# A change to a kernel

A Trainium2 kernel in Tile for eight cores. Each change is traced through the code before it is run; then its result is given, and at the end why.

## The inputs

From the reference program:

~~~python
D_MODEL = 1024
BATCH = 1
SEQ = 2048
DEPTH = 1
CHUNK = 64
MIX_WIDTH = D_MODEL
POOL_WIDTH = MIX_WIDTH // 2
POOL_WINDOWS = (2, 4, 8, 16)
POOL_GROUPS = len(POOL_WINDOWS)
POOL_GROUP_DIM = POOL_WIDTH // POOL_GROUPS
DN_WIDTH = MIX_WIDTH - POOL_WIDTH
DN_HEADS = 4
DN_HEAD_DIM = DN_WIDTH // DN_HEADS
CONV_K = 4
IN_COLS = POOL_WIDTH + 4 * DN_WIDTH + 2 * DN_HEADS
MEM_LEN = 256
XA_HEADS = 4
XA_HEAD_DIM = D_MODEL // XA_HEADS
D_FF = 4 * D_MODEL
EPS = 1e-6
kernel_name = "hymba_pool_gdn_memxattn_layer"
_drawn_inputs = setup_float32
def setup_float32(seed: int = 0) -> dict:
    key = jax.random.key(0)
    ks = jax.random.split(key, 24)
    def nrm(k, shape, scale):
        return jax.random.normal(k, shape, jnp.float32) * scale
    def gain(k, shape):
        return 1.0 + 0.05 * jax.random.normal(k, shape, jnp.float32)
    L = DEPTH
    return {
        "x": nrm(ks[0], (BATCH, SEQ, D_MODEL), 1.0),
        "mem": nrm(ks[1], (BATCH, MEM_LEN, D_MODEL), 1.0),
        "norm_mix_g": gain(ks[2], (L, D_MODEL)),
        "w_in": nrm(ks[3], (L, D_MODEL, IN_COLS), D_MODEL ** -0.5),
        "w_pool": nrm(ks[4], (L, POOL_GROUPS, POOL_GROUP_DIM, POOL_GROUP_DIM), POOL_GROUP_DIM ** -0.5),
        "pool_scale": gain(ks[5], (L, POOL_WIDTH)),
        "conv_w": nrm(ks[6], (L, CONV_K, 3 * DN_WIDTH), CONV_K ** -0.5),
        "a_log": jnp.log(jax.random.uniform(ks[7], (L, DN_HEADS), jnp.float32, 1.0, 16.0)),
        "dt_bias": 0.5 + 0.1 * jax.random.normal(ks[8], (L, DN_HEADS), jnp.float32),
        "dn_out_norm_g": gain(ks[9], (L, DN_HEAD_DIM)),
        "w_out": nrm(ks[10], (L, MIX_WIDTH, D_MODEL), MIX_WIDTH ** -0.5),
        "norm_xattn_g": gain(ks[11], (L, D_MODEL)),
        "mem_norm_g": gain(ks[12], (L, D_MODEL)),
        "w_xq": nrm(ks[13], (L, D_MODEL, D_MODEL), D_MODEL ** -0.5),
        "w_xk": nrm(ks[14], (L, D_MODEL, D_MODEL), D_MODEL ** -0.5),
        "w_xv": nrm(ks[15], (L, D_MODEL, D_MODEL), D_MODEL ** -0.5),
        "w_xo": nrm(ks[16], (L, D_MODEL, D_MODEL), D_MODEL ** -0.5),
        "norm_mlp_g": gain(ks[17], (L, D_MODEL)),
        "w_up": nrm(ks[18], (L, D_MODEL, D_FF), D_MODEL ** -0.5),
        "w_down": nrm(ks[19], (L, D_FF, D_MODEL), D_FF ** -0.5),
        "final_norm_g": gain(ks[20], (D_MODEL,)),
    }
def setup_float32(seed=0):
    import zlib
    import numpy as np
    out = dict(_drawn_inputs(seed))
    spreads = {}
    factors = {'dt_bias': 8.0,
     'dn_out_norm_g': 3.243,
     'norm_xattn_g': 8.0,
     'mem_norm_g': 8.0,
     'norm_mlp_g': 6.526}
    for name, (base, spread) in spreads.items():
        noise = np.random.default_rng([zlib.crc32(name.encode()), seed]).standard_normal(out[name].shape)
        drawn = base * np.exp(spread * noise) if base else spread * noise
        out[name] = __import__('jax').numpy.asarray(drawn.astype(out[name].dtype))
    for name, factor in factors.items():
        out[name] = (out[name] * factor).astype(out[name].dtype)
    return out
def setup_inputs():
    return {k: jnp.asarray(v).astype(jnp.bfloat16) for k, v in setup_float32(0).items()}
~~~

## The kernel

This version passes the check below. Parts that the changes do not touch are left out, as marked.

~~~python
import math
from collections import deque
from contextlib import ExitStack
import concourse.bass as bass
from concourse import mybir
from concourse.libnrt import PhysicalAddress, get_dma_mask_from_physical, logical_to_physical_core_id
AF = mybir.ActivationFunctionType
ALU = mybir.AluOpType
AX = mybir.AxisListType
BF = mybir.dt.bfloat16
F32 = mybir.dt.float32
HF = mybir.dt.float16
P = 128
NCORES = 8
ROWS = 256
HALO = 16
D = 1024
EPS = 1e-6
# ... lines 19 to 39 left out
class Kernel:
# ... lines 41 to 48 left out
    def ps(self, shape, dtype=F32, tag="mm", bufs=None):
        return self.pp.tile(shape, dtype, tag=tag, name=tag, bufs=bufs or (6 if tag == "mm" else 2))
    def copy(self, out, in_, eng=None):
        if eng is None:
            self.rr ^= 1
            eng = "v" if self.rr else "s"
        if eng == "v":
# ... lines 56 to 58 left out
    def rstd_from(self, out, ss, scale, eps_tile, bias=0.0):
        n = ss.shape[0]
        t = self.np.tile([P, ss.shape[1]], F32, name="lnt", tag="lnt%d" % ss.shape[1])
        self.act(t[:n], ss, AF.Ln, bias=eps_tile[:n], scale=scale)
        self.act(out, t[:n], AF.Exp, scale=-0.5)
    def silu_exp(self, x, shape):
        e = self.sp.tile(shape, F32, name="esig", tag="esig", bufs=2)
        self.act(e[:], x, AF.Exp, scale=-1.0)
        self.act(e[:], e[:], AF.Ln, bias=1.0)
# ... lines 68 to 122 left out
    def bcast_load(self, name, n, pool=None, eng=None):
# ... lines 124 to 126 left out
        (eng or self.nc.gpsimd).dma_start(t[:], src.to_broadcast([P, n]))
        return t
    def load_inputs(self):
        nc, ins = self.nc, self.ins
        x = ins["x"]
        self.xt = self.ap.tile([P, 2, D], BF, name="xt")
        self.xh = self.ap.tile([HALO, D], BF, name="xh", tag="zs")
# ... lines 134 to 137 left out
        hs = ((self.pid_s + 7) % 8) * ROWS + (ROWS - HALO)
        rows = lambda i: nc.sync.dma_start(self.xt[:, i, :], x[0, bass.ds(self.pid_s * ROWS + i * P, P), :])
        rows(0)
        nc.sync.dma_start(self.xh[:], x[0, bass.ds(hs, HALO), :])
        rows(1)
        self.w_k = self.load_w("w_in", 1024, 512)
        nc.sync.dma_start(self.w_ba[:], ins["w_in"][0][:, 2560:2568].rearrange("(k p) n -> p k n", p=P))
        self.dtb = self.bcast_load("dt_bias", 4, eng=nc.sync)
        self.alog = self.bcast_load("a_log", 4, eng=nc.sync)
# ... lines 147 to 150 left out
        self.mem = self.ap.tile([P, 2, D], BF, name="mem", tag="mA")
# ... lines 152 to 160 left out
        self.g_xa = self.ap.tile([P, D], BF, name="g_xa")
        nc.sync.dma_start(self.g_xa[:], ins["norm_xattn_g"][0:1, :].to_broadcast([P, D]))
        self.w_pool = self.cp.tile([P, 4, P], BF, name="w_pool")
        nc.sync.dma_start(self.w_pool[:], ins["w_pool"][0].rearrange("g c d -> c g d"))
    def consts(self):
# ... lines 166 to 168 left out
        self.eps = f("eps", [P, 1], F32)
# ... lines 170 to 175 left out
        vec.memset(self.eps[:], EPS)
# ... lines 177 to 184 left out
        vec.tensor_scalar(self.notfirst[:], self.oh[:, 0:1], -1.0, 1.0, ALU.mult, ALU.add)
        cwh = f("cwh", [56, P], HF)
        self.rc = f("rc", [P, HALO], F32)
        vec.tensor_copy(cwh[:], self.cw[:])
        def select(name, dt, op, pattern, base, mult, src=None):
# ... lines 190 to 194 left out
        self.pw = cp.tile([P, HALO], F32, name="pw")
        pool.iota(self.pw[:], pattern=[[1, HALO]], base=1, channel_multiplier=0,
# ... lines 197 to 199 left out
        self.m_str = select("m_str", HF, ALU.is_gt, [[1, P]], 0, -1)
        self.m1 = f("m1", [P, P], HF)
        pool.memset(self.m1[:], 0.0)
        v = self.m1[:].rearrange("p (m s) -> p m s", s=2)
        o = self.onesb[:].rearrange("p (m s) -> p m s", s=2)
        pool.affine_select(out=v[:, :, 1:2], in_=o[:, :, 1:2], compare_op=ALU.is_equal, fill=0.0,
                           base=0, pattern=[[-2, 64], [0, 1]], channel_multiplier=1)
        self.negb, self.mlev = negb, {}
        for b in LEVELS:
            self.mlev[b] = f("mlev%d" % b, [P, 64], HF)
        for b in LEVELS:
            self.level_mask(b)
        pt = self.ps([P, 56], HF, tag="tp")
        nc.tensor.transpose(pt[:], cwh[:], self.ident[:56, :56])
        self.cwT = f("cwT", [P, 56], F32)
        vec.tensor_copy(self.cwT[:], pt[:])
        vec.reciprocal(self.rc[:], self.pw[:])
        self.diag = self.ap.tile([P, 8, 4, P], HF, name="diag", tag="big")
        self.diag_q = self.ap.tile([P, 4, 4, P], HF, name="diag_q")
        self.m_inc = cp.tile([P, P], HF, name="m_inc")
        pool.affine_select(out=self.m_inc[:], in_=self.onesb[:], compare_op=ALU.is_ge, fill=0.0,
                           base=0, pattern=[[1, P]], channel_multiplier=-1)
    def level_mask(self, b):
        m = 64 // b
        v = self.mlev[b][:].rearrange("p (m e) -> p m e", e=b)
        o = self.negb[:, 0:64].rearrange("p (m e) -> p m e", e=b)
        sel = self.nc.gpsimd.affine_select
        sel(out=v, in_=o, compare_op=ALU.is_ge, fill=0.0, base=-b, pattern=[[-2 * b, m], [0, b]], channel_multiplier=1)
        sel(out=v, in_=v, compare_op=ALU.is_ge, fill=0.0, base=2 * b - 1, pattern=[[2 * b, m], [0, b]],
            channel_multiplier=-1)
    def taps(self, t, j):
        return self.diag_q[:, t, j, :] if t < 4 else self.diag[:, t - 4, j, :]
    def make_diag(self, t, eng=None):
        for j in range(4):
            c = j * 12 + t
            if eng is self.nc.scalar:
                eng.activation(self.taps(t, j), self.ident[:], AF.Copy, scale=self.cwT[:, c:c + 1])
            else:
                (eng or self.nc.gpsimd).tensor_scalar(self.taps(t, j), self.ident[:], self.cwT[:, c:c + 1], None,
                                                      ALU.mult)
    def late_consts(self):
        nc, cp = self.nc, self.cp
        self.cnt = cp.tile([P, 4, HALO], F32, name="cnt")
        for g, w in enumerate((2, 4, 8, 16)):
            t = cp.tile([P, HALO], F32, name="cn%d" % g)
            nc.gpsimd.tensor_scalar(t[:], self.rc[:], 1.0 / w, -1.0 / w, ALU.max, ALU.add)
            nc.gpsimd.tensor_scalar(self.cnt[:, g, :], t[:], self.oh[:, 0:1], 1.0 / w, ALU.mult, ALU.add)
    def late_gains(self):
        nc, cp = self.nc, self.cp
        gh = cp.tile([13, P], HF, name="gh")
        nc.vector.tensor_copy(gh[:], self.gains[:])
        return gh
    def gains_T(self, gh):
        nc = self.nc
        pt = self.ps([P, 13], HF, tag="tp")
        nc.tensor.transpose(pt[:], gh[:], self.ident[:13, :13])
        gT = self.cp.tile([P, 13], F32, name="gT")
        self.gmT, self.psT, self.goT = gT[:, 0:8], gT[:, 8:12], gT[:, 12:13]
        return lambda: nc.vector.tensor_copy(gT[:], pt[:])
    def sumsq(self, src, n=P, eng="s", cols=D):
        nc = self.nc
        ss = self.np.tile([P, 1], F32, name="ss", tag="ss", bufs=6)
        junk = self.np.tile([P, D], BF, name="junk", tag="junk" + eng, bufs=1)
        if eng == "s":
            nc.scalar.activation(junk[:n, :cols], src, AF.Square, accum_out=ss[:n])
        else:
            nc.vector.tensor_tensor_reduce(out=junk[:n, :cols], in0=src, in1=src, scale=1.0, scalar=0.0,
                                           op0=ALU.mult, op1=ALU.add, accum_out=ss[:n])
        return ss
    def transposes(self, src, n=P, cut=4, tag="tp"):
        pts = [self.ps([P, hi - lo, n], HF, tag=tag) for lo, hi in ((0, cut), (cut, 8))]
        for k in range(8):
            out = pts[0][:, k, :] if k < cut else pts[1][:, k - cut, :]
            self.nc.tensor.transpose(out, src[:n, k * P:(k + 1) * P], self.ident[:n, :n])
        return pts
    def norm_in(self):
        nc, npool = self.nc, self.np
        self.hT = hT = self.ap.tile([P, 8, HALO + ROWS], HF, name="hT")
        x0, x1 = self.xt[:, 0, :], self.xt[:, 1, :]
        small = lambda: npool.tile([P, 1], F32, name="rs", tag="rs", bufs=8)
# ... lines 280 to 311 stand in the diff
        for _ in range(n):
            self.nc.tensor.matmul(t[:, 0:P], lhsT=self.onesb[:], rhs=self.onesb[:], start=True, stop=True)
    def gain_copy(self, out, pts, gT):
        nc = self.nc
        for k in range(3):
            nc.scalar.activation(out[:, k, :], pts[0][:, k, :], AF.Copy, scale=gT[:, k:k + 1])
        nc.vector.tensor_tensor(out[:, 3:8, :], pts[1][:], bc(gT[:, 3:8], [P, 5, P]), ALU.mult)
    def proj_ba(self):
        nc, hT = self.nc, self.hT
        pb = self.ps([P, 2, 8])
        for i in range(2):
            for k in range(8):
                nc.tensor.matmul(pb[:, i, :], lhsT=hT[:, k, HALO + i * P:HALO + (i + 1) * P], rhs=self.w_ba[:, k, :],
                                 start=(k == 0), stop=(k == 7))
        self.ba = self.ap.tile([P, 2, 8], F32, name="ba")
        nc.vector.tensor_copy(self.ba[:], pb[:])
    def fill(self, n=1):
        for _ in range(n):
            if self.pend:
                self.pend()
                self.pend = None
            if self.units:
                pe, self.pend = self.units.popleft()
                pe()
    def flush(self):
        while self.units or self.pend:
            self.fill()
    def unit(self, pe, ev=None):
        self.units.append((pe, ev))
    def proj_mm(self, w, h, halo=4):
        pr = self.ps([P, halo + ROWS])
        for k in range(8):
# ... lines 344 to 349 stand in the diff
            for j in range(4):
                self.nc.tensor.matmul(pc[:, u, :], lhsT=self.taps(t0 + hp * 2 + u, j),
                                      rhs=raw[:, u, 1 + j:1 + j + ROWS], start=(j == 0), stop=(j == 3))
        return pc
    def raw_tile(self):
        return self.sp.tile([P, 2, 4 + ROWS], HF, name="raw", tag="raw", bufs=4)
    def proj_units(self, name):
        w, t0 = {"q": (self.w_q, 0), "v": (self.w_v, 8)}[name]
        if name == "q":
            dst = self.cs[name] = self.ap.tile([P, 4, ROWS], HF, name="c_q")
        raws, st = {}, {}
        def proj(h):
            def pe():
                if h % 2 == 0:
                    raws[h // 2] = self.raw_tile()
                st[h] = self.proj_mm(w, h)
            def ev():
                self.copy(raws[h // 2][:, h % 2, :], st[h][:], "s")
            return pe, ev
        def conv(hp):
            def pe():
                st["c", hp] = self.conv_mm(raws[hp], t0, hp)
            def ev():
                self.act(dst[:, hp * 2:hp * 2 + 2, :], st["c", hp][:], AF.Silu)
            return pe, ev
        def conv_rows(c):
            def pe():
                pc = st["c", c] = self.ps([P, 4, P])
                for h in range(4):
                    for j in range(4):
                        lo = 1 + j + c * P
                        self.nc.tensor.matmul(pc[:, h, :], lhsT=raws[h // 2][:, h % 2, lo:lo + P],
                                              rhs=self.taps(t0 + h, j), start=(j == 0), stop=(j == 3))
            def ev():
                self.act(self.vk2[:, c, :, 0, :], st["c", c][:], AF.Silu)
            return pe, ev
        cv = conv if name == "q" else conv_rows
        return [proj(0), proj(1), proj(2), cv(0), proj(3), None, cv(1)]
    def zero_x(self, levels):
        for li in levels:
            for c in range(2):
                x = self.X[li, c][:].bitcast(F32).rearrange("p h (m s e) -> p (h m) s e", s=2, e=LEVELS[li] // 2)
                self.nc.gpsimd.memset(x[:, :, 1, :], 0.0)
    def k_path(self):
        nc, sp = self.nc, self.sp
        for t_ in (6, 7):
            self.make_diag(t_)
        self.X = {(li, c): sp.tile([P, 4, P], HF, name="X", tag="X%d%d" % (li, c), bufs=1)
                  for li in range(6) for c in range(2)}
        self.late_consts()
        self.zero_x(range(2))
        self.make_diag(5, nc.vector)
        gh = self.late_gains()
        self.units, self.pend = deque(), None
        self.cs, self.hat = {}, {}
        self.vk2 = self.ap.tile([P, 2, 4, 2, P], HF, name="vk2")
        ck = self.ap.tile([P, 4, ROWS], HF, name="c_k")
        kh = self.ap.tile([P, 4, ROWS], HF, name="h_k")
        raws = [self.raw_tile() for _ in range(2)]
        g = self.ap.tile([P, 2, 4], F32, name="g")
        self.beta = beta = self.ap.tile([P, 2, 4], F32, name="beta")
        t = lambda n, s=(P, 2, 4), d=F32: sp.tile(list(s), d, name=n, bufs=1)
        t1, t2, t3, ea = t("t1"), t("t2"), t("t3"), t("ea", (P, 4))
        def ev_raw(h, pr):
            self.copy(raws[h // 2][:, h % 2, :], pr[:], "sv"[h // 2])
        def silu_k(hp, pc):
            sl = slice(hp * 2, hp * 2 + 2)
            e = self.silu_exp(pc[:], [P, 2, ROWS])
            def mul():
                nc.vector.tensor_tensor(ck[:, sl, :], pc[:], e[:], ALU.mult)
                sq = sp.tile([P, 2, ROWS], BF, name="sq", tag="sq", bufs=2)
                nc.vector.tensor_tensor(sq[:], ck[:, sl, :], ck[:, sl, :], ALU.mult)
                return sq
            return mul
        def norm_k(hp, sq):
            sl = slice(hp * 2, hp * 2 + 2)
            pq = self.ps([P, 2, ROWS])
            nc.tensor.matmul(pq[:], lhsT=self.onesb[:], rhs=sq[:], start=True, stop=True)
            ln = sp.tile([P, 2, ROWS], F32, name="lnq", tag="lnq", bufs=1)
            self.act(ln[:], pq[:], AF.Ln, bias=self.eps[:])
# ... lines 430 to 437 stand in the diff
        g_copy = self.gains_T(gh)
        p2 = self.proj_mm(self.w_k, 2)
        self.copy(raws[0][:, 1, :], p1[:], "v")
        b8, a8 = self.ba[:, :, 0:4], self.ba[:, :, 4:8]
        nc.vector.tensor_tensor(t2[:], a8, mid(self.dtb[:], 2), ALU.add)
        self.act(t1[:], b8, AF.Exp, scale=-1.0)
        self.act(ea[:], self.alog[:], AF.Exp)
        nc.scalar.activation(t3[:], t2[:], AF.Abs)
        self.act(t3[:], t3[:], AF.Exp, scale=-1.0)
        self.act(t3[:], t3[:], AF.Ln, bias=1.0)
        nc.vector.tensor_scalar(t1[:], t1[:], 1.0, None, ALU.add)
        nc.vector.reciprocal(beta[:], t1[:])
        nc.vector.scalar_tensor_tensor(t2[:], t2[:], 0.0, t3[:], ALU.max, ALU.add)
        nc.vector.scalar_tensor_tensor(g[:], t2[:], -1.0, mid(ea[:], 2), ALU.mult, ALU.mult)
        gh16 = t("gh16", (P, 2, 4), HF)
        nc.vector.tensor_scalar(gh16[:], g[:], -30000.0, None, ALU.max)
        gts, self.DTb = [], []
        for c in range(2):
            gt = sp.tile([P, 4, P], HF, name="gt", tag="gt%d" % c, bufs=1)
            gts.append(gt)
            (nc.gpsimd if c else nc.vector).tensor_tensor(gt[:], mid(self.ut[:], 4), bc(gh16[:, c, :], [P, 4, P]),
                                                          ALU.mult)
        for c in range(2):
            dtb = self.ap.tile([P, 4, P], HF, name="dtb%d" % c)
            nc.gpsimd.tensor_tensor(dtb[:], mid(self.m_str[:], 4), bc(beta[:, c, :], [P, 4, P]), ALU.mult)
            self.DTb.append(dtb)
        for t_ in (10, 11):
            self.make_diag(t_)
        self.zero_x(range(2, 6))
        vu, qu, pu = self.proj_units("v"), self.proj_units("q"), self.pool_units()
        self.zs = self.ap.tile([P, 2, 512], HF, name="zs")
        order = [pu[0], pu[1], vu[0], vu[1], vu[2], vu[4], vu[3], vu[6], pu[2], pu[3],
                 qu[0], qu[1], qu[2], qu[4]]
        self.q_conv = [qu[3], qu[6]]
        self.units.extend(order)
        z0 = {}
        def z0_mm(half):
            z0[0] = self.z_mm(0, half, z0.get(0))
        self.unit(lambda: z0_mm(0))
        self.unit(lambda: z0_mm(1), lambda: self.act(self.zs[:, 0, :], z0[0][:], AF.Silu))
        c0 = self.conv_mm(raws[0], 4, 0)
        ev_raw(2, p2)
        mul0 = silu_k(0, c0)
        p3 = self.proj_mm(self.w_k, 3)
        self.copy(raws[1][:, 1, :], p3[:], "v")
        pg = self.ps([P, 3, 8])
        for m, lt in enumerate((self.ut, self.sl, self.onesb)):
            nc.tensor.matmul(pg[:, m], lhsT=lt[:], rhs=gh16[:].rearrange("p c h -> p (c h)"), start=True, stop=True)
        self.dt, self.egb = [], []
        def decay(c):
            pd = self.ps([P, 4, P])
            nc.tensor.matmul(pd[:], lhsT=self.sl[:], rhs=gts[c][:], start=True, stop=True)
            d = self.ap.tile([P, 4, P], HF, name="dt%d" % c)
            self.act(d[:], pd[:], AF.Exp)
            self.dt.append(d)
        decay(0)
        sq0 = mul0()
        c1 = self.conv_mm(raws[1], 4, 1)
        mul1 = silu_k(1, c1)
        decay(1)
        self.fill()
        fin0 = norm_k(0, sq0)
        dtb1 = [sp.tile([P, 4, P], HF, name="dtb1", tag="T%d" % c, bufs=1) for c in range(2)]
        def dtb(c):
            nc.vector.tensor_tensor(self.DTb[c][:], self.dt[c][:], self.DTb[c][:], ALU.mult)
            nc.vector.tensor_tensor(dtb1[c][:], self.DTb[c][:], mid(self.m1[:], 4), ALU.mult)
        g_copy()
        for t_ in (8, 9):
            self.make_diag(t_, nc.vector)
        sq1 = mul1()
        self.fill()
        dtb(0)
        fin0()
        dtb(1)
        self.fill()
        fin1 = norm_k(1, sq1)
        self.window(3, nc.gpsimd)
        fin1()
        self.fill(2)
        self.hat["k"] = kh
# ... lines 518 to 535 left out
    def solve(self):
# ... lines 537 to 571 left out
        for li, b in enumerate(LEVELS):
# ... lines 573 to 586 left out
            for c in C:
                if b < 64:
# ... lines 589 to 596 left out
                    else:
                        nc.vector.tensor_tensor(half(T[c], 0), half(T[c], 0), comp(pt[c]), ALU.add)
# ... lines 599 to 606 left out
                else:
                    nc.vector.tensor_tensor(half(U[c], 1), half(U[c], 1), comp(pu[c]), ALU.add)
# ... lines 609 to 623 left out
    def transitions(self):
# ... lines 625 to 644 left out
        A = apool.tile([P, 4, P], HF, name="A0")
        AT = [apool.tile([P, 4, P], HF, name="AT%d" % c) for c in C]
# ... lines 647 to 665 left out
        p1 = mm4(lambda h: A[:, h, :], lambda h: AT[1][:, h, :])
        p2 = mm4(lambda h: AT[1][:, h, :], lambda h: B[0][:, h, :])
        for v in range(2):
            nc.scalar.copy(self.mine[:, :, v, 0:P], p1[:])
        halves = lambda t: t[:].rearrange("p h (v e) -> p h v e", v=2)
        nc.vector.tensor_tensor(self.mine[:, :, :, P:192], halves(p2), halves(B[1]), ALU.add)
    def broadcast(self, pairs):
        with self.tc.collective(replica_groups=GROUPS, shared_outs=[e for e, _ in pairs], sems=len(pairs)) as cc:
            incs = [cc.remote_dma_broadcast_einops(e, m, remote_sem=sem, repeat="R p f -> S p R f")
                    for sem, (e, m) in zip(cc.sems, pairs)]
            for sem, inc, (e, _) in zip(cc.sems, incs, pairs):
                cc.wait_inc(sem, inc, acquire=[e])
    def exchange(self):
        nc, sp, apool, hT = self.nc, self.sp, self.ap, self.hT
# ... lines 680 to 697 left out
    def beside(self):
# ... lines 699 to 704 left out
        self.hat["q"] = apool.tile([P, 4, ROWS], HF, name="h_q")
        self.act_set(EXPLN)
        self.pq, self.sqs = [], []
        for hp in range(2):
            s2 = cq[:, hp * 2:hp * 2 + 2, :]
            sq = sp.tile([P, 2, ROWS], BF, name="sq", tag="sq", bufs=2)
# ... lines 711 to 730 left out
        for r in range(1, 7):
            c = nc.tensor.matmul(pS[:, r, :], lhsT=ab[:, r, 0:P], rhs=S[:, r, :], start=True, stop=True)
            c = nc.vector.tensor_tensor(S[:, r + 1, :], pS[:, r, :], ab[:, r, P:192], ALU.add)
# ... lines 734 to 737 left out
    def q_sums(self):
        for sq in self.sqs:
            p = self.ps([P, 2, ROWS])
            self.nc.tensor.matmul(p[:], lhsT=self.onesb[:], rhs=sq[:], start=True, stop=True)
            self.pq.append(p)
    def q_norm(self, hp):
        nc, sp = self.nc, self.sp
        cq, qh = self.cs["q"], self.hat["q"]
        ln = sp.tile([P, 2, ROWS], F32, name="lnq", tag="lnq", bufs=1)
        self.act(ln[:], self.pq[hp][:], AF.Ln, bias=self.eps[:])
        rb = sp.tile([P, 2, ROWS], HF, name="rb", tag=("rb", "u1")[hp], bufs=1)
        self.act(rb[:], ln[:], AF.Exp, scale=-0.5, bias=self.nb[:])
# ... lines 750 to 752 left out
    def z_mm(self, i, half=None, pz=None):
        pz = pz or self.ps([P, 512])
        for k in range(8) if half is None else range(half * 4, half * 4 + 4):
            self.nc.tensor.matmul(pz[:], lhsT=self.hT[:, k, HALO + i * P:HALO + (i + 1) * P],
                                  rhs=self.w_z[:, k, :], start=(k == 0), stop=(k == 7))
        return pz
    def pool_units(self):
        self.pool_u = {}
        self.pooled = self.ap.tile([P, 4, ROWS], HF, name="pooled")
        st = {}
        def unit(g):
            def pe():
                st[g] = self.proj_mm(self.w_pl, g, HALO)
            def ev():
                u = self.sp.tile([P, HALO + ROWS], F32, name="pu", tag="gt%d" % g if g < 2 else "pu%d" % g, bufs=1)
# ... lines 768 to 771 left out
    def window(self, g, e):
        sp, W, w = self.sp, HALO + ROWS, 2 << g
        src, step = self.pool_u[g], 1
        while step < w:
            nx = sp.tile([P, W], F32, name="pw", tag="pw")
            lo = 2 * step - 1
            e.tensor_tensor(nx[:, lo:W], src[:, lo:W], src[:, lo - step:W - step], ALU.add)
            src, step = nx, 2 * step
        u, pooled = self.pool_u[g], self.pooled
        f = sp.tile([P, HALO], F32, name="pf", tag="pf")
        e.tensor_tensor(f[:], src[:, HALO:2 * HALO], self.cnt[:, g, :], ALU.mult)
        e.tensor_tensor(pooled[:, g, 0:HALO], f[:], u[:, HALO:2 * HALO], ALU.subtract)
        if e is self.nc.vector:
            e.scalar_tensor_tensor(pooled[:, g, HALO:ROWS], src[:, 2 * HALO:W], 1.0 / w, u[:, 2 * HALO:W],
                                   ALU.mult, ALU.subtract)
        else:
            e.tensor_scalar(src[:, 2 * HALO:W], src[:, 2 * HALO:W], 1.0 / w, None, ALU.mult)
            e.tensor_tensor(pooled[:, g, HALO:ROWS], src[:, 2 * HALO:W], u[:, 2 * HALO:W], ALU.subtract)
# ... lines 790 to 815 left out
    def mem_stats(self):
# ... lines 817 to 819 left out
        for i in range(2):
            junk = self.np.tile([P, D], BF, name="junk", tag="junks", bufs=1)
            nc.scalar.activation(junk[:], self.mem[:, i, :], AF.Square, accum_out=self.mss[:, i:i + 1])
    def mem_rstd(self):
        self.rstd_from(self.mrs[:], self.mss[:], 1.0 / D, self.eps)
    def mem_scale(self):
        self.mhn = []
        for i in range(2):
            t = self.np.tile([P, D], HF, name="hn", tag="hn")
            self.nc.vector.tensor_scalar(t[:], self.mem[:, i, :], self.mrs[:, i:i + 1], None, ALU.mult)
            self.mhn.append(t)
    def mem_T(self, i):
        if i == 0:
            self.mT = self.ap.tile([P, 8, ROWS], HF, name="mT", tag="mA")
        pts = self.transposes(self.mhn[i])
        out = self.mT[:, :, i * P:(i + 1) * P]
        self.nc.vector.tensor_tensor(out[:, 0:4, :], pts[0][:], bc(self.gmT[:, 0:4], [P, 4, P]), ALU.mult)
        self.nc.vector.tensor_tensor(out[:, 4:8, :], pts[1][:], bc(self.gmT[:, 4:8], [P, 4, P]), ALU.mult)
    def mem_k(self, half, eng=None):
# ... lines 839 to 844 left out
        if half:
            self.copy(self.kvmine[:, 0:256], self.pk[:], eng)
# ... lines 847 to 858 left out
    def pool_out(self):
        nc = self.nc
        self.yT = self.keep.tile([P, 8, ROWS], HF, name="yT")
        banks = []
        for u in range(2):
            pm = self.ps([P, 2, ROWS])
# ... lines 865 to 879 left out
    def scan(self):
        nc, sp = self.nc, self.sp
        C, H = (0, 1), range(4)
        self.hx = self.keep.tile([P, 2, D], F32, name="hx")
# ... lines 884 to 907 left out
        self.rstd_from(ro[0][:], so[0][:], 1.0 / P, self.eps)
        for h in H:
            nc.scalar.activation(scr[1][:], po[1][:, h, :], AF.Square, accum_out=so[1][:, h:h + 1])
        self.rstd_from(ro[1][:], so[1][:], 1.0 / P, self.eps)
        self.norms = [RowNorm(self, i, fast=not i) for i in C]
        na, nb = self.norms
        self.nT = self.keep.tile([P, 8, ROWS], HF, name="nT")
# ... lines 915 to 937 left out
        na.add(0, self.wph[0, 0], self.xt[:, 0, :])
        self.wout(0, 1, 1)
        na.add(1, self.wph[0, 1], self.xt[:, 0, :])
# ... lines 941 to 944 left out
        for j in range(2):
            nb.add(j, self.wph[1, j], self.xt[:, 1, :])
        nb.scale(self.g_xa)
    def to_root(self, cc, sems, r0, n, y, every, bounds):
        nc, tc = self.nc, self.tc
        o = self.out[0].rearrange("(r t) (q d) -> q t r d", t=ROWS, q=P // n)[:, r0:r0 + n]
        pieces = list(zip(bounds, bounds[1:]))
        for arm in tc.SwitchCoreId([ENG.Pool]):
# ... lines 953 to 958 left out
            for sem, e, (lo, hi) in zip(sems, every, pieces):
                if rank:
                    cc.remote_dma(e[:, rank - 1, :], y[(lo, hi)][:], remote_sem=sem, pid=pa.pnc,
# ... lines 962 to 964 left out
        for e, (lo, hi) in zip(every, pieces):
            last = r0 + n == ROWS
            own = y[(lo, hi)][:]
            (nc.scalar if last else nc.sync).dma_start(
                o[:, :, 0, lo:hi] if n < P else o[0, :, 0, lo:hi], own)
            for q in range(P // n):
                (nc.scalar if last and q % 2 else nc.sync).dma_start(o[q, :, 1:, lo:hi], e[q * n:(q + 1) * n])
    def tail(self):
# ... lines 973 to 976 left out
        g_ml = self.bcast_load("norm_mlp_g", D, apool, nc.sync)
        g_fi = self.bcast_load("final_norm_g", D, apool, nc.sync)
        w_up = [self.load_w("w_up", j * 512, 512, pool=self.lw if j % 3 == 0 else None, after=sent)
                for j in range(8)]
        w_dn = [self.load_w("w_down", 0, D, k0=4 * j, nk=4, pool=self.lw if j % 3 == 0 else None) for j in range(8)]
        h = self.hx
        R = [slice(i * P, (i + 1) * P) for i in range(2)]
        new = lambda name, dt=HF, tag=None: apool.tile([P, 8, ROWS], dt, name=name, tag=tag or name)
# ... lines 985 to 993 left out
        def scores(i, hps=(0, 1)):
# ... lines 995 to 998 left out
            for hp in hps:
# ... lines 1000 to 1008 left out
                for u in range(2):
                    hh = hp * 2 + u
                    self.act(pr[:, hh, :], p[:, u, :], AF.Exp, scale=1.0 / 16.0, bias=mx[:, hh:hh + 1],
                             accum_out=sm[:, hh:hh + 1])
        def soft(i):
            pr, sm, _ = pS[i]
# ... lines 1015 to 1038 left out
        def xo(i, j, ks=range(8)):
# ... lines 1040 to 1044 left out
            if 7 in ks:
                self.norms[i].add(j, ph)
# ... lines 1047 to 1071 left out
        aT = apool.tile([P, 32, ROWS], BF, name="aT")
# ... lines 1073 to 1084 left out
        for r0, n in ((128, 64), (192, 32), (224, 32)):
            q, w = P // n, D // (P // n)
# ... lines 1087 to 1094 left out
            nc.vector.tensor_reduce(part[:], self.ident[:].rearrange("p (a m) -> p m a", a=q), axis=AX.X, op=ALU.add)
# ... lines 1096 to 1106 left out
        for m in range(12, 32, 2):
            up(range(m, m + 2), slice(0, ROWS))
        batches = ((0, 128, (0, 512, 1024), (0, 512, 1024)), (128, 64, (0, 512), (0, 512)),
                   (192, 32, (0, 256), (0, 256)), (224, 32, (0, 256), (0, 256)))
        every = [[apool.tile([P, NCORES - 1, hi - lo], BF, name="every%d_%d" % (r0, lo)) for lo, hi in zip(b, b[1:])]
                 for r0, _, _, b in batches]
# ... lines 1113 to 1117 left out
        with self.tc.collective(replica_groups=GROUPS, shared_outs=[e[:] for e in flat], sems=len(flat) + 1) as cc:
            passed = cc.remote_sem_update_broadcast(cc.sems[-1]).ins.remote_sem_inc()
            free = deque(cc.sems)
            for (r0, n, steps, bounds), ev in zip(batches, every):
                sems = [free.popleft() for _ in ev]
                nrm = na if n == P else BatchNorm(self, r0, n, hb[r0], fold[n], g_fq[n])
                nrm.start(len(steps) - 1)
                q, w = P // n, D // (P // n)
                for j, (lo, hi) in enumerate(zip(steps, steps[1:])):
                    pd = self.ps([P, hi - lo])
                    for k in range(32):
                        for u in range(q):
                            nc.tensor.matmul(pd[u * n:(u + 1) * n, :], lhsT=aT[:, k, r0:r0 + n],
                                             rhs=w_dn[k // 4][:, k % 4, u * w + lo:u * w + hi],
                                             start=(k == 0), stop=(k == 31))
                        if k * (hi - lo) >= 3300 and late:
                            late.popleft()()
                    nrm.add_cols(j, lo, hi, pd)
# ... lines 1136 to 1141 left out
class BatchNorm:
    def __init__(self, kern, r0, n, h, fold, g):
        self.k, self.h, self.fold, self.g, self.n = kern, h, fold, g, n
    def start(self, n):
        self.ss = self.k.np.tile([P, n], F32, name="ss%d" % n, tag="ss%d" % n, bufs=4)
    def add_cols(self, j, lo, hi, psum):
        k, nc = self.k, self.k.nc
        sl = slice(lo, hi)
        nc.vector.tensor_tensor(self.h[:, sl], psum[:], self.h[:, sl], ALU.add)
        junk = k.np.tile([P, D], BF, name="junk", tag="junks", bufs=1)
        nc.scalar.activation(junk[:, sl], self.h[:, sl], AF.Square, accum_out=self.ss[:, j:j + 1])
    def scale_cols(self, g, bounds):
        k, nc = self.k, self.k.nc
        w = bounds[-1]
        lo, hi = slice(0, w // 2), slice(w // 2, w)
        hg = k.ap.tile([P, w // 2], F32, name="hg%d" % w)
        nc.gpsimd.tensor_tensor(hg[:], self.h[:, lo], self.g[:, lo], ALU.mult)
        m = self.ss.shape[1]
        tot = k.ps([P, 1], tag="tp")
        for j in range(m):
            nc.tensor.matmul(tot[:], lhsT=self.fold[:], rhs=self.ss[:, j:j + 1], start=(j == 0), stop=(j == m - 1))
        rs = k.np.tile([P, 1], F32, name="rs", tag="rs", bufs=8)
        k.rstd_from(rs[:], tot[:], 1.0 / D, k.eps)
        y = k.sp.tile([P, w], BF, name="yout", tag="yout%d" % w)
        nc.scalar.activation(y[:, lo], hg[:], AF.Copy, scale=rs[:])
        nc.vector.scalar_tensor_tensor(y[:, hi], self.h[:, hi], rs[:], self.g[:, hi], ALU.mult, ALU.mult)
        return {tuple(bounds): y}
class RowNorm:
    def __init__(self, kern, i, fast=False):
        self.fast = fast
        self.k, self.h = kern, kern.hx[:, i, :]
        self.ss = None
    def start(self, n):
        self.ss = self.k.np.tile([P, n], F32, name="ss%d" % n, tag="ss%d" % n, bufs=4)
    def add(self, j, psum, res=None):
# ... lines 1177 to 1179 left out
    def add_cols(self, j, lo, hi, psum, res=None):
        k, nc = self.k, self.k.nc
        sl = slice(lo, hi)
        n = self.ss.shape[1]
        if j < n - 1:
            nc.vector.tensor_tensor(self.h[:, sl], psum[:], (self.h if res is None else res)[:, sl], ALU.add)
        else:
            self.bias = k.np.tile([P, 1], F32, name="bias", tag="rs", bufs=8)
            part = self.ss[:, 0:1]
            if n > 2:
                part = k.np.tile([P, 1], F32, name="part", tag="rs", bufs=8)
                nc.vector.tensor_reduce(part[:], self.ss[:, 0:n - 1], axis=AX.X, op=ALU.add)
                part = part[:]
            nc.vector.tensor_tensor(self.h[:, sl], psum[:], (self.h if res is None else res)[:, sl], ALU.add)
            nc.vector.tensor_scalar(self.bias[:], part, 1.0 / D, EPS, ALU.mult, ALU.add)
        junk = k.np.tile([P, D], BF, name="junk", tag="junks", bufs=1)
        nc.scalar.activation(junk[:, sl], self.h[:, sl], AF.Square, accum_out=self.ss[:, j:j + 1])
    def rstd(self):
        k, nc = self.k, self.k.nc
        rs = k.np.tile([P, 1], F32, name="rs", tag="rs", bufs=8)
        n = self.ss.shape[1]
        k.rstd_from(rs[:], self.ss[:, n - 1:n], 1.0 / D, self.bias)
        return rs
    def scale_cols(self, g, bounds):
# ... lines 1204 to 1206 left out
        lo, hi = pieces[0]
        hg = k.ap.tile([P, hi - lo], F32, name="hg%d" % len(bounds))
        k.nc.gpsimd.tensor_tensor(hg[:], self.h[:, lo:hi], g[:, lo:hi], ALU.mult)
        rs = self.rstd()
        y[lo, hi] = t = tile(hi - lo)
        k.nc.scalar.activation(t[:], hg[:], AF.Copy, scale=rs[:])
        for lo, hi in pieces[1:]:
            y[lo, hi] = t = tile(hi - lo)
            k.nc.vector.scalar_tensor_tensor(t[:], self.h[:, lo:hi], rs[:], g[:, lo:hi], ALU.mult, ALU.mult)
        return y
    def scale(self, g):
        k, nc = self.k, self.k.nc
        self.hn = k.np.tile([P, D], HF, name="hn", tag="hn")
# ... lines 1220 to 1223 left out
        rs = self.rstd()
        for sl in half:
            if self.fast and sl is half[0]:
                nc.scalar.activation(self.hn[:, sl], hg[:], AF.Copy, scale=rs[:])
            else:
                self.scaled = nc.vector.scalar_tensor_tensor(self.hn[:, sl], self.h[:, sl], rs[:], g[:, sl], ALU.mult,
                                                             ALU.mult)
    def to(self, outT):
        k, nc = self.k, self.k.nc
        for j in range(2):
            pt = k.ps([P, 4, P], HF, tag="tp")
            for c in range(4):
                nc.tensor.transpose(pt[:, c, :], self.hn[:, (j * 4 + c) * P:(j * 4 + c + 1) * P], k.ident[:])
            k.copy(outT[:, j * 4:j * 4 + 4, :], pt[:], "vs"[j] if self.fast else "sv"[j])
~~~

## The check

Each version is built for the chip and then run in the instruction-level simulator with its race detector on. The run must end, and the outputs must be finite and agree with the reference within bounds. A version can fail by a data race, a semaphore race, a deadlock, NaN or inf, wrong values, a read of memory that it has not written, or a refusal by the build. The simulator fills memory that was never written with NaN and refuses most reads of bytes that still belong to an earlier tile. Tile gives a tile its slot at its first write; tiles of one tag take their slots in the order in which the code first writes them, while other ready work may be reordered; a deadlock over slots is found when the kernel is built. The race detector takes semaphore waits and drains, with what follows from them, as order. Queue order serves between TensorE's matmuls and transposes, except in the row-tile case below; on another engine it does not order a compute instruction's write after an earlier compute instruction's read, whatever the distance. It also counts as data races, when nothing orders them, two engines on one PSUM bank and 32-partition quadrant, reads included; two matmuls from different row tiles of one tiling mode into one bank and quadrant; and two Pool instructions in which different Q7 cores both read or both write the same 16 partitions, the cores being counted from each operand's start partition. A wait on an engine's compute instruction covers its earlier compute instructions. Most reads of SBUF or PSUM bytes last written under another tensor's name are refused, padding included.

## Change 1, to the kernel above

~~~diff
--- before.py
+++ after.py
@@ -280,32 +280,34 @@
         warm = self.ps([P, 512])
         self.warm(warm, 31)
         rs = [small() for _ in range(3)]
-        ssh = self.sumsq(self.xh[:], HALO, eng="v")
-        ss1 = self.sumsq(self.xt[:, 1, 0:512], eng="v", cols=512)
-        bias1 = small()
-        nc.vector.tensor_scalar(bias1[:], ss1[:], 1.0 / D, EPS, ALU.mult, ALU.add)
-        ss0 = self.sumsq(x0)
-        self.rstd_from(rs[0][:], ss0[:], 1.0 / D, self.eps)
+        bias = [small(), small()]
+        def half_sum(i):
+            ss = self.sumsq(self.xt[:, i, 0:512], eng="v", cols=512)
+            nc.vector.tensor_scalar(bias[i][:], ss[:], 1.0 / D, EPS, ALU.mult, ALU.add)
+        half_sum(0)
+        ss0 = self.sumsq(self.xt[:, 0, 512:D], cols=512)
+        self.rstd_from(rs[0][:], ss0[:], 1.0 / D, bias[0])
+        hn = [npool.tile([P, D], HF, name="hn", tag="hn") for _ in range(2)]
+        nc.vector.tensor_scalar(hn[0][:], x0, rs[0][:], None, ALU.mult)
+        half_sum(1)
+        ssh = self.sumsq(self.xh[:], HALO)
         self.rstd_from(rs[2][:HALO], ssh[:HALO], 1.0 / D, self.eps)
         ss1 = self.sumsq(self.xt[:, 1, 512:D], cols=512)
-        self.rstd_from(rs[1][:], ss1[:], 1.0 / D, bias1)
-        hn = [npool.tile([P, D], HF, name="hn", tag="hn") for _ in range(2)]
+        self.rstd_from(rs[1][:], ss1[:], 1.0 / D, bias[1])
         hnh = self.ap.tile([HALO, D], HF, name="hnh", tag="c_q")
         rh = small()
-        nc.vector.tensor_scalar(hn[0][:], x0, rs[0][:], None, ALU.mult)
+        gT = self.cwT[:, 48:56]
+        pts = self.transposes(hn[0], cut=3)
+        self.gain_copy(hT[:, :, HALO:HALO + P], pts, gT)
         nc.vector.tensor_tensor(rh[:HALO], rs[2][:HALO], self.notfirst[:HALO], ALU.mult)
         nc.vector.tensor_scalar(hnh[:], self.xh[:], rh[:HALO], None, ALU.mult)
         nc.vector.tensor_scalar(hn[1][:], x1, rs[1][:], None, ALU.mult)
-        gT = self.cwT[:, 48:56]
-        pts = self.transposes(hn[0], cut=3)
-        self.gain_copy(hT[:, :, HALO:HALO + P], pts, gT)
         self.warm(warm, 3)
         ph = self.ps([P, 8, HALO], HF)
         for k in range(8):
             nc.tensor.transpose(ph[:, k, :], hnh[:, k * P:(k + 1) * P], self.ident[:HALO, :HALO])
         nc.vector.tensor_tensor(hT[:, :, 0:HALO], ph[:], bc(gT, [P, 8, HALO]), ALU.mult)
         pts = self.transposes(hn[1], cut=3, tag="mm")
-        self.warm(warm, 8)
         self.gain_copy(hT[:, :, HALO + P:], pts, gT)
         self.make_diag(4, nc.vector)
     def warm(self, t, n):
@@ -344,6 +346,15 @@
             self.nc.tensor.matmul(pr[:], lhsT=w[:, k, h * P:(h + 1) * P], rhs=self.hT[:, k, HALO - halo:],
                                   start=(k == 0), stop=(k == 7))
         return pr
+    def proj_pair(self, w, h, halo=4):
+        prs = [self.ps([P, halo + ROWS]) for _ in range(2)]
+        for lo, hi in ((0, halo + P), (halo + P, halo + ROWS)):
+            for u in range(2):
+                for k in range(8):
+                    self.nc.tensor.matmul(prs[u][:, lo:hi], lhsT=w[:, k, (h + u) * P:(h + u + 1) * P],
+                                          rhs=self.hT[:, k, HALO - halo + lo:HALO - halo + hi],
+                                          start=(k == 0), stop=(k == 7))
+        return prs
     def conv_mm(self, raw, t0, hp):
         pc = self.ps([P, 2, ROWS])
         for u in range(2):
@@ -430,8 +441,7 @@
             rb = sp.tile([P, 2, ROWS], HF, name="rb", tag="rb", bufs=1)
             self.act(rb[:], ln[:], AF.Exp, scale=-0.5)
             return lambda: nc.vector.tensor_tensor(kh[:, sl, :], ck[:, sl, :], rb[:], ALU.mult)
-        p0 = self.proj_mm(self.w_k, 0)
-        p1 = self.proj_mm(self.w_k, 1)
+        p0, p1 = self.proj_pair(self.w_k, 0)
         self.mem_stats()
         ev_raw(0, p0)
         self.proj_ba()
~~~

### Trace

1. The hunks in order:
 - `norm_in`, sums: row half 0 now goes through `half_sum(0)` on Vector plus a half sum on Scalar. The halo sum `ssh` moves from Vector to Scalar. A second bias tile appears. Tags touched: `rs`, `ss`, `junkv`, `junks`, `lnt1`, `hn`.
 - `norm_in`, order: `hn[0]` is scaled earlier, and its transposes (tag `tp`) and `gain_copy` now stand before `rh`, `hnh` and `hn[1]`.
 - `self.warm(warm, 8)` is removed.
 - `proj_pair` is added: two `mm` PSUM tiles, two column ranges, eight k each, reading `hT` and `w_k`.
 - `k_path`: two `proj_mm` calls become `p0, p1 = self.proj_pair(self.w_k, 0)`.

2. Arithmetic of the sums. `half_sum(0)` computes `bias[0] = ss/1024 + EPS` from `self.xt[:, 0, 0:512]`. `ss0` sums columns 512 to 1023. `rstd_from(rs[0][:], ss0[:], 1.0 / D, bias[0])` gives Ln(ss0/1024 + bias[0]), then Exp with scale -0.5. The whole row is counted once and EPS once. Row half 1 has the same form with `bias[1]`. The halo sums the full 1024 columns (`cols=D` by default) and uses `self.eps`, so EPS enters once. In `rstd_from`, `eps_tile[:n]` slices a [128,1] F32 tile, legal as an ACTIVATE bias operand by the Trainium skill's ScalarE page. The values agree with the old form up to rounding.

3. Is every byte written before it is read? `ssh` is written on partitions 0 to 15 by `accum_out=ss[:n]` with n=16, and read as `ssh[:HALO]`. `rs[2][:HALO]` is written and read on the same 16 partitions, and so is `rh[:HALO]`. `bias[0]` is written by the tensor_scalar in `half_sum(0)`, which precedes the Ln in the code. `bias[1]` is written by `half_sum(1)` before the Ln for `rs[1]`. `xt[:, 0, :]` comes from `rows(0)`, and `xh` from its DMA. `self.eps` is set by `vec.memset`. All closed.

4. Could a tag run out of slots?
 - `rs`, bufs=8: three `rs`, two `bias` and `rh` make six, against five before.
 - `ss`, bufs=6: half 0, `ss0`, half 1, `ssh`, second half 1 make five, against four before.
 - `junkv` and `junks` have one slot each. Vector writes two in order. Scalar writes three in order, `ss0`, `ssh`, `ss1`, then the two in `mem_stats`. Nobody reads a junk tile, so each is released after its own instruction.
 - `lnt1`: first writes come in the order `rs[0]`, `rs[2]`, `rs[1]`, the same as before. Each is read by the next Exp on Scalar and released.
 - `hn`: the tiles are named earlier, but slots go at first write, `hn[0]` then `hn[1]`. The depth of that pool is in left-out lines; even with one slot, `hn[1]` would wait only for the transposes of `hn[0]`, which depend on nothing later than `hn[0]`.
 No growth in bytes, since the tags and tile sizes exist already.

5. Is there a cycle between the queues?
 - Vector: half 0, `bias[0]`, `hn[0]` (waits for `rs[0]`), half 1, `bias[1]`, the `gain_copy` part (waits for transposes), `rh`, `hnh`, `hn[1]`, the halo product, the second `gain_copy` part.
 - Scalar: `ss0`, Ln (waits for `bias[0]`), Exp, `ssh`, Ln, Exp, `ss1`, Ln (waits for `bias[1]`), Exp, three copies from `pts[0]`, and three more from `pts[0]` of the second `gain_copy`.
 - TensorE: warm 31, eight transposes of `hn[0]`, warm 3, halo transposes, eight transposes of `hn[1]`.
 The Ln for `rs[1]` needs Vector up to `bias[1]`, which needs `hn[0]`, which needs only `rs[0]`. The first Vector gain product needs only TensorE after `hn[0]`. Every wait points to an earlier line of the code, so no cycle forms.

6. Banks in the reordered part. `transposes(hn[0], cut=3)` takes two `tp` tiles, [P,3,128] and [P,5,128] in HF: 768 and 1280 bytes, one bank each. The earlier `tp` tile in `consts` is released by `vec.tensor_copy(self.cwT[:], pt[:])`, before any use of `gT`. Scalar reads `pts[0]` and Vector reads `pts[1]`, in different banks. The next `tp` tile, in `gains_T`, waits for one of these to be read out. No collision.

7. The `mm` slots, six in number: `warm`, `ph`, two transposes of `hn[1]`, `p0`, `p1`. That is exactly six, and the seventh, `pb` in `proj_ba`, can take the slot of `warm`, whose last write is now `self.warm(warm, 3)`. Does removing the eight warm matmuls drop an ordering something needed? They wrote only `warm[:, 0:P]`, and no printed line reads it. Nothing depended on them.

8. `proj_pair` indices. With halo=4 the tile is [P,260] F32, 1040 bytes, within a 2 KiB bank. Range one: (0,132) reads `hT` columns 12 to 143, width 132. Range two: (132,260) reads 144 to 271, width 128. `hT` has 16+256=272 columns. Together they cover 12 to 271, exactly what `proj_mm` reads with `HALO - halo:`. Weights: h=0, u=0 takes columns 0:128 and u=1 takes 128:256, as `proj_mm(w,0)` and `proj_mm(w,1)` did.

9. Does the second `start=True` damage the first range? The sequence is u=0 k=0..7 in bank p0, columns 0 to 131; then u=1 in bank p1; then u=0 columns 132 to 259, with `start` at k=0. By the Trainium skill's PSUM page a `first_mm` clears the `has_written` bits of the whole bank, but not the data. Group one finished at k=7 and no matmul adds to columns 0 to 131 again. For k=1..7 of range two, the bits on columns 132 to 259 have been set by k=0 and addition follows. A fault would need the groups interleaved within one bank; between p0's two groups stand only p1's matmuls, in another bank. The sums are complete.

10. Order of hT and p0. Range one reads columns from the halo product (0:16) and the first `gain_copy` (16:144). Range two reads the second `gain_copy` (144:272). Each is written before `k_path` projects, under the name `hT`, and Tile tracks the dependence. `ev_raw(0, p0)` and `self.copy(raws[0][:, 1, :], p1[:], "v")` read whole tiles, so they wait for both ranges. Scalar reading p0 while TensorE fills p1 or `pb` touches a different bank. All projections contract over 128 partitions, so no new row tile arises.

11. Operand rules. `nc.scalar.activation(junk[:16, :1024], xh, AF.Square, ...)` is the form already used with 128 rows, with SBUF operands starting at partition 0. The Vector half sum has in0 and in1 on the same start partition. `xh` shares tag `zs`; its last reader is still `hnh`, and the later `zs` write waits for release.

12. Weighing. No fault was found. The riskiest new access is the second column range in one bank with its own `start`; it closes because `for k in range(8)` completes each group before the other range of that bank begins. The slot counts fit and no wait cycle exists. The forecast is that the version passes.

Verdict before the run: it passes the check (chance of passing: 93 in 100).

### Result

The version passed the check.

## Why change 1 passed

A near version read memory that it had not written, or went out of bounds:

~~~text
concourse.bass_interp.WorkerFailure: Worker process crashed during simulation: 1 (exit code 1), 2 (exit code 1), 3 (exit code 1), 4 (exit code 1), 5 (exit code 1), 6 (exit code 1), 7 (exit code 1), 8 (exit code 1)
Worker 1 raised RuntimeError: Attempt to read data for sbuf tensor rs_257 (id: 54) accessed memory that's uninitialized
(The other workers' errors are in this exception's `raised`, and on stderr.)
~~~

From that version to this one:

~~~diff
--- before.py
+++ after.py
@@ -288,13 +288,13 @@
         ss0 = self.sumsq(self.xt[:, 0, 512:D], cols=512)
         self.rstd_from(rs[0][:], ss0[:], 1.0 / D, bias[0])
+        hn = [npool.tile([P, D], HF, name="hn", tag="hn") for _ in range(2)]
+        nc.vector.tensor_scalar(hn[0][:], x0, rs[0][:], None, ALU.mult)
+        half_sum(1)
         ssh = self.sumsq(self.xh[:], HALO)
         self.rstd_from(rs[2][:HALO], ssh[:HALO], 1.0 / D, self.eps)
         ss1 = self.sumsq(self.xt[:, 1, 512:D], cols=512)
         self.rstd_from(rs[1][:], ss1[:], 1.0 / D, bias[1])
-        hn = [npool.tile([P, D], HF, name="hn", tag="hn") for _ in range(2)]
         hnh = self.ap.tile([HALO, D], HF, name="hnh", tag="c_q")
         rh = small()
-        nc.vector.tensor_scalar(hn[0][:], x0, rs[0][:], None, ALU.mult)
-        half_sum(1)
         gT = self.cwT[:, 48:56]
         pts = self.transposes(hn[0], cut=3)
~~~

The place that could most easily have broken is `bias[1]`. `bias = [small(), small()]` only names the tiles; the second is filled inside `half_sum(1)`, by `nc.vector.tensor_scalar(bias[i][:], ss[:], 1.0 / D, EPS, ALU.mult, ALU.add)`. It is read by the Ln in `self.rstd_from(rs[1][:], ss1[:], 1.0 / D, bias[1])`.

Tile draws its dependences from the accesses in the order the code writes them, so a read traced before the write cannot be made to wait for it. In the passing version `half_sum(1)` stands above that `rstd_from`, and the read waits for Vector.

In the near version `half_sum(1)` stood below it. The Ln read a [P, 1] tile that nothing had yet written. The message names `rs_257`; all `small()` tiles bear the name `rs`, so the tile is `bias[1]`, the only one of them whose first write came after a read. `hn[0]` and its `tensor_scalar` moved too, but `hn[0]` still followed `rs[0]`, so that move cannot cause the message.

The other risk, two groups with their own `start` in one bank in `proj_pair`, holds because `for k in range(8)` ends each group before the next begins there. By the Trainium skill's PSUM page, `first_mm` clears bits and leaves data.

On a chip. No chip run of this version is shown, and a pass in the simulator leaves that open.

The trace in hindsight. The forecast was right. Step 3 decided it: "`bias[1]` is written by `half_sum(1)` before the Ln for `rs[1]`", the very order that the near version lacked. Step 12 ranked the second column range as the riskiest access, while the near failure lay in the bias order.

Recounted: `rs` six against five, `ss` five against four, 768 and 1280 bytes, 260 columns at 1040 bytes, and ranges 12 to 143 and 144 to 271 all hold.

Step 4 left the depth of the `hn` pool to left-out lines, and step 11 took the other users of tag `zs` partly from unseen lines; the pass settles both for the simulator.

To carry over. When a change moves the fill of a small tile into a helper and reorders the calls, check for each tile that the call that fills it stands in the code above the first line that reads it, not only above the tile's use in time.
